# A change to a kernel

A Trainium2 kernel in raw Bass for eight cores. Each change is traced through the code before it is run; then its result is given, and at the end why.

## The inputs

From the reference program:

~~~python
D_MODEL = 1024
BATCH = 8
SEQ = 2048
DEPTH = 4
N_MIXERS = 2
N_A = (DEPTH + 1) // 2
N_B = DEPTH // 2
CONV_WIDTH = 31
POOL_WINDOWS = (2, 4, 8, 16)
N_POOL_GROUPS = len(POOL_WINDOWS)
POOL_GROUP = D_MODEL // N_POOL_GROUPS
D_FF = int(math.ceil(8 * D_MODEL / 3 / 256) * 256)
DN_ALPHA = float((2 * DEPTH) ** 0.25)
DN_BETA = float((8 * DEPTH) ** -0.25)
LN_EPS = 1e-5
kernel_name = "hybrid_conformer_conv_multiscale_pool_deepnorm"
def setup_inputs(seed: int = 0) -> dict:
    key = jax.random.key(seed)
    ks = jax.random.split(key, 24)
    f32 = jnp.float32
    D, C = D_MODEL, POOL_GROUP
    nrm = lambda k, shape, s: (jax.random.normal(k, shape, f32) * s).astype(f32)
    return {
        "x": nrm(ks[0], (BATCH, SEQ, D), 1.0),
        "a_w_in": nrm(ks[1], (N_A, D, 2 * D), D ** -0.5),
        "a_b_in": nrm(ks[2], (N_A, 2 * D), 0.01),
        "a_w_dw": nrm(ks[3], (N_A, CONV_WIDTH, 1, D), CONV_WIDTH ** -0.5),
        "a_b_dw": nrm(ks[4], (N_A, D), 0.01),
        "a_ln_g": 1.0 + nrm(ks[5], (N_A, D), 0.01),
        "a_ln_b": nrm(ks[6], (N_A, D), 0.01),
        "a_w_out": nrm(ks[7], (N_A, D, D), DN_BETA * D ** -0.5),
        "a_b_out": nrm(ks[8], (N_A, D), 0.01),
        "p_w": nrm(ks[9], (N_B, N_POOL_GROUPS, C, C), DN_BETA * C ** -0.5),
        "p_b": nrm(ks[10], (N_B, N_POOL_GROUPS, C), 0.01),
        "p_scale": 1.0 + nrm(ks[11], (N_B, D), 0.01),
        "ffn_w_gate": nrm(ks[12], (DEPTH, D, D_FF), D ** -0.5),
        "ffn_w_up": nrm(ks[13], (DEPTH, D, D_FF), D ** -0.5),
        "ffn_w_down": nrm(ks[14], (DEPTH, D_FF, D), DN_BETA * D_FF ** -0.5),
        "ln1_g": 1.0 + nrm(ks[15], (DEPTH, D), 0.01),
        "ln1_b": nrm(ks[16], (DEPTH, D), 0.01),
        "ln2_g": 1.0 + nrm(ks[17], (DEPTH, D), 0.01),
        "ln2_b": nrm(ks[18], (DEPTH, D), 0.01),
    }
~~~

## The kernel

This version passes the check below. Parts that the changes do not touch are left out, as marked.

~~~python
import contextlib
import numpy as np
import concourse.bass as bass
import concourse.mybir as mybir
from concourse.bass_utils import run_bass_kernel_spmd
F32 = mybir.dt.float32
BF16 = mybir.dt.bfloat16
AF = mybir.ActivationFunctionType
ALU = mybir.AluOpType
D = 1024
SEQ = 2048
NB = 8
DEPTH = 4
DFF = 2816
NJ = DFF // 128
HJ = NJ // 2
KW = 31
ALPHA = float((2 * DEPTH) ** 0.25)
EPS = 1e-5
NT = 512
NP = 2 * NT
# ... lines 22 to 28 stand in the diff
POOL_W = (2, 4, 8, 16)
SELF_WIN = 1000000000
class Sched:
    ENGS = ("pe", "act", "dve", "pool", "sp")
    DMA_LAT = 4.0
    DMA_RATE = 280.0e3
    SEM_LAT = 0.3
    TABLE = 1.28
    SLACK = {"pe": 0.25, "act": 0.1, "dve": 0.1, "pool": 0.0, "sp": 0.0}
    def __init__(self):
# ... lines 39 to 41 left out
        self.last_w = {}
        self.readers = {}
# ... lines 44 to 46 left out
        self.boost = 0.0
    def op(self, eng, fn, reads=(), writes=(), dma=None, dur=0.7, size=0, boost=0.0, table=None, lat=0.0):
        self.items.append((eng, fn, tuple(reads), tuple(writes), dma, dur, size, boost + self.boost, table, lat))
    def plan(self):
        n = len(self.items)
        preds = [set() for _ in range(n)]
        last_w, readers = {}, {}
# ... lines 54 to 74 left out
        for i in range(n - 1, -1, -1):
            it = self.items[i]
            tail = 0.0
            for s in succs[i]:
                same = self.items[s][0] == it[0] and it[4] is None
# ... lines 80 to 90 left out
        table = None
        order = []
        self.when = [0.0] * n
        while len(order) < n:
# ... lines 95 to 110 left out
            if it[8] is not None:
                if it[8] != table:
                    fin += self.TABLE
                table = it[8]
# ... lines 115 to 118 left out
            for s in succs[i]:
                same = self.items[s][0] == e and it[4] is None
                ready[s] = max(ready[s], fin + (0.0 if same else self.SEM_LAT))
# ... lines 122 to 124 left out
        self.order = order
        for i in order:
            self.commit(self.items[i])
    def commit(self, item):
        eng, fn, reads, writes, dma = item[:5]
        idx = len(self.ops[eng])
        deps = []
        for r in reads:
            if r in self.last_w:
                deps.append(self.last_w[r])
        for w in writes:
            if w in self.last_w:
                deps.append(self.last_w[w])
            deps.extend(self.readers.get(w, ()))
        need = {}
        for (sk, val, peng, pidx, pdma) in deps:
            if (not pdma) and peng == eng and dma is None:
                if pidx < idx - SELF_WIN or eng == "pe":
                    continue
            if self.seen[eng].get(sk, 0) >= val:
                continue
            if need.get(sk, 0) < val:
                need[sk] = val
        for sk, val in need.items():
            self.seen[eng][sk] = val
        if dma is None:
# ... lines 151 to 153 left out
        else:
            self.semkeys.add(dma)
            self.dcnt[dma] = self.dcnt.get(dma, 0) + 1
            tick = (dma, 16 * self.dcnt[dma], eng, idx, True)
            inc = (dma, 16)
# ... lines 159 to 165 left out
    def final_wait(self, eng, keys):
        need = {}
        for k in keys:
            t = self.last_w.get(k)
            cands = list(self.readers.get(k, ()))
            if t is not None:
                cands.append(t)
            for (sk, val, *_r) in cands:
                if need.get(sk, 0) < val:
                    need[sk] = val
        self.ops[eng].append((list(need.items()), None, None))
def _columns():
    at = {}
    n = 0
    def add(name, width):
        nonlocal n
        at[name] = n
        n += width
    add("g1", 8 * DEPTH)
# ... lines 185 to 199 stand in the diff
    at["raw"] = n
    for l in range(2):
        add(f"hb{l}", 16)
        add(f"sa{l}", 8)
    add("ag1", 8 * DEPTH)
    add("ab1", 8 * DEPTH)
    add("ag2", 8 * DEPTH)
    add("ab2", 8 * DEPTH)
    at["end"] = n
    return at
COL = _columns()
def build(layers):
    nc = bass.Bass("TRN2", target_bir_lowering=False)
    def dram(name, shape, kind="ExternalInput", dt=F32):
        return nc.dram_tensor(name, list(shape), dt, kind=kind).ap()
    x_d = dram("x", [8, 128, SEQ])
    y_d = dram("y", [8, 128, SEQ], kind="ExternalOutput")
    cst_d = dram("cst", [128, COL["raw"]])
    wgu_d = {L: dram(f"wgu{L}", [NJ, 128, 2048]) for L in layers}
    wd_d = {L: dram(f"wd{L}", [16, 128, HJ * 128]) for L in layers}
# ... lines 220 to 226 stand in the diff
        def sb(name, shape, dt=F32):
            return es.enter_context(nc.sbuf_tensor("sb_" + name, list(shape), dt))
        R = sb("R", [128, 8, SEQ])
        xT = sb("xT", [128, 2, 8, NP], BF16)
# ... lines 231 to 237 stand in the diff
        lnS = sb("lnS", [128, 2, NT])
        lnQ = sb("lnQ", [128, 2, NT])
        lnX = sb("lnX", [128, 2, NT])
        sgF = sb("sgF", [128, 2, NT])
        vbt = sb("vbt", [128, NT])
        tgt = sb("tgt", [128, NT])
        cst = sb("cst", [128, COL["end"]])
        xh = sb("xh", [128, 2, 8, PP])
        fx = sb("fx", [128, 2, 16])
        ps = es.enter_context(nc.psum_tensor("ps", [128, 8, NT], F32))
        Yb = Y[:].bitcast(BF16)
# ... lines 249 to 255 stand in the diff
            return cst[:, o:o + n]
        def RK(c, q, part=None):
            if q < 3:
                return [("R", c, q)]
            return [("R", c, q, p) for p in ((0, 1) if part is None else (part,))]
        def rq(c, q):
            return R[:, c, q * NT:(q + 1) * NT]
        PE_MM = 0.218
        DV = 0.72
        BOOST = 1000.0
        EVICT = 5000.0
        MIX = 200.0
# ... lines 268 to 274 stand in the diff
                                                  op0=ALU.mult),
                 reads=[("C0",)], writes=[("CD", name)], dur=0.2, boost=9 * BOOST)
        def consts():
            for l in range(2):
                derive(f"hb{l}", 16, f"bin{l}", 0.5)
                derive(f"sa{l}", 8, f"scale{l}", 1.0 / ALPHA)
            for k in ("1", "2"):
                derive("ag" + k, 8 * DEPTH, "g" + k, ALPHA)
                derive("ab" + k, 8 * DEPTH, "b" + k, ALPHA)
            S.op("dve", lambda e: e.tensor_tensor(out=col("ab2", 8, 8), in0=col("ab2", 8, 8),
                                                  in1=col("bout1", 0, 8), op=ALU.add),
                 reads=[("C0",), ("CD", "ab2")], writes=[("CD", "ab2")], dur=0.2, boost=8 * BOOST)
            for l in range(2):
                o = 16 * l
                S.op("dve", lambda e, l=l: e.tensor_tensor(out=fx[:, 0, 8 * l:8 * l + 8],
                                                           in0=col(f"scale{l}", 0, 8),
                                                           in1=col(f"pb{l}", 0, 8), op=ALU.mult),
# ... lines 292 to 296 left out
        def flip(k, n=2):
            v = flips.get(k, 0)
            flips[k] = v + 1
            return v % n
        class Ring:
# ... lines 302 to 305 left out
            def load(self, after=()):
                if self.loaded >= len(self.seq):
                    return
                slot = self.loaded % self.depth
                ap, width = self.seq[self.loaded][1:]
                self.loaded += 1
                S.op("pool", lambda e: e.dma_start(out=self.buf[:, slot, 0:width], in_=ap), reads=after,
                     writes=[(self.name, slot)], dma=f"d_{self.name}{slot}", dur=0.6, size=128 * width * 4,
                     boost=EVICT if self.name == "WF" else 0.0)
            def get(self, tag):
                assert self.seq[self.asked][0] == tag, (self.seq[self.asked][0], tag)
                slot = self.asked % self.depth
                self.asked += 1
                return slot
        order = []
        for L in layers:
# ... lines 322 to 325 left out
        for pr, L in order:
# ... lines 327 to 335 left out
        for pr, L in order:
# ... lines 337 to 354 left out
        hT32 = hT[:].bitcast(F32)
        def sums(st):
            if st in (0, 1):
                return (lnS[:, st, :], lnQ[:, st, :], [("LS", st, 0), ("LS", st, 1)], [("LQ", st, 0), ("LQ", st, 1)])
            if st == 2:
                return (hT32[:, 8, :], hT32[:, 9, :], [("HT", 8, 0), ("HT", 8, 1)], [("HT", 9, 0), ("HT", 9, 1)])
            p = st[1]
            return (lnS[:, 1, p * NH:(p + 1) * NH], lnQ[:, 1, p * NH:(p + 1) * NH], [("LS", 1, p)], [("LQ", 1, p)])
        def width(st):
            return NH if isinstance(st, tuple) else NT
        def tt(n):
            return DV if n == NT else 0.42
        def ln_acc(st, c, z, zkeys, z_first=None):
            s_, q_, sk, qk = sums(st)
            n = width(st)
            if c == 0:
                S.op("act", lambda e: e.activation(out=q_, in_=z, func=AF.Square),
                     reads=zkeys, writes=qk, dur=0.65)
                return
            i = flip("lnX")
            S.op("act", lambda e: e.activation(out=lnX[:, i, 0:n], in_=z, func=AF.Square),
                 reads=zkeys, writes=[("LX", i)], dur=0.65)
            if c == 1:
                z0, k0 = z_first
                S.op("dve", lambda e: e.tensor_tensor(out=s_, in0=z0, in1=z, op=ALU.add),
                     reads=list(k0) + list(zkeys), writes=sk, dur=tt(n))
            else:
                S.op("dve", lambda e: e.tensor_tensor(out=s_, in0=s_, in1=z, op=ALU.add),
# ... lines 383 to 388 stand in the diff
            n = width(st)
            def mm(e):
                e.matmul(ps[:, bm, 0:n], onesm, s_, start=True, stop=True)
                return e.matmul(ps[:, bq, 0:n], onesm, q_, start=True, stop=True)
            S.op("pe", mm, reads=sk + qk + [("C0",)], writes=[("PS", bm), ("PS", bq)], dur=1.75 * n / NT)
            i = flip("lnX")
            S.op("act", lambda e: e.activation(out=lnX[:, i, 0:n], in_=ps[:, bm, 0:n], func=AF.Square),
                 reads=[("PS", bm)], writes=[("LX", i)], dur=0.65)
            S.op("act", lambda e: e.activation(out=s_, in_=ps[:, bm, 0:n], func=AF.Copy),
                 reads=[("PS", bm)], writes=sk, dur=0.65)
            S.op("dve", lambda e: e.tensor_tensor(out=q_, in0=ps[:, bq, 0:n], in1=lnX[:, i, 0:n], op=ALU.subtract),
                 reads=[("PS", bq), ("LX", i)], writes=qk, dur=tt(n))
            S.op("act", lambda e: e.activation(out=q_, in_=q_, func=AF.Ln, bias=EPS, scale=1.0),
                 reads=qk, writes=qk, dur=0.7, table="exp")
            S.op("act", lambda e: e.activation(out=q_, in_=q_, func=AF.Exp, scale=-0.5),
                 reads=qk, writes=qk, dur=0.7, table="exp", boost=2 * EVICT)
            for c in range(8):
                z, zk = tiles[c]
                S.op("dve", lambda e, z=z: e.tensor_tensor(out=z, in0=z, in1=s_, op=ALU.subtract),
                     reads=list(zk) + sk, writes=zk, dur=tt(n))
                S.op("dve", lambda e, z=z: e.tensor_tensor(out=z, in0=z, in1=q_, op=ALU.mult),
                     reads=list(zk) + qk, writes=zk, dur=tt(n))
                out(c)
# ... lines 412 to 421 left out
        def to_R(c, q, g, b, keys, part=None):
# ... lines 423 to 428 left out
            S.op("act", lambda e: e.activation(out=R[:, c, lo:hi], in_=R[:, c, lo:hi], func=AF.Identity, bias=b,
                                               scale=g),
                 reads=RK(c, q, part) + [("C0",)] + keys, writes=RK(c, q, part), dur=0.86 if part is None else 0.5)
        def ln1_out(q, L):
            def out(c):
                to_xT(c, q, col("g1", 8 * L + c), col("b1", 8 * L + c))
                to_R(c, q, col("ag1", 8 * L + c), col("ab1", 8 * L + c), [("CD", "ag1"), ("CD", "ab1")])
            return out
        def ln2_out(q, L, part=None):
            lo, hi = span(q, part)
            def out(c):
                if L == DEPTH - 1:
                    to_R(c, q, col("g2", 8 * L + c), col("b2", 8 * L + c), [], part)
                    if c % 2 == 1:
                        S.op("sp", lambda e: e.dma_start(
                            out=y_d[c - 1:c + 1, :, lo:hi].rearrange("c p t -> p c t"),
                            in_=R[:, c - 1:c + 1, lo:hi]),
                            reads=RK(c - 1, q, part) + RK(c, q, part), writes=[("Y_D", c, q, part)],
                            dma=f"d_y{q}_{part}_{c}", dur=0.7, size=(hi - lo) * 1024)
                    return
                if L % 2 == 1:
                    to_xT(c, q, col("g2", 8 * L + c), col("b2", 8 * L + c))
                to_R(c, q, col("ag2", 8 * L + c), col("ab2", 8 * L + c), [("CD", "ag2"), ("CD", "ab2")])
            return out
        def ln2(q, L, st, banks, part=None):
            tiles = r_tiles(q, part)
# ... lines 455 to 457 left out
        def ffn_stage(pr, L):
            def bank():
                return flip("fb", 4)
            def down(c, h, w, wk, part=None):
# ... lines 462 to 466 left out
                def mm(e):
                    ins = None
                    for jj in range(HJ):
                        ins = e.matmul(ps[:, b, 0:n], w[:, jj * 128:(jj + 1) * 128], hT[:, jj, at:at + n],
                                       start=(jj == 0), stop=(jj == HJ - 1))
                    return ins
# ... lines 473 to 477 left out
            def up(hf, jj, h, slot):
                bg, bu = bank(), bank()
                def mm(e, off, b):
                    ins = None
                    for k in range(8):
                        ins = e.matmul(ps[:, b, :], wF[:, slot, off + k * 128:off + (k + 1) * 128],
                                       xT[:, pr, k, h * NT:(h + 1) * NT], start=(k == 0), stop=(k == 7))
                    return ins
# ... lines 486 to 488 left out
                S.op("pe", lambda e: mm(e, 1024, bu), reads=[("WF", slot)] + xk,
                     writes=[("PS", bu), ("FSEQ",)], dur=8 * PE_MM)
                i = flip("sgF")
                S.op("act", lambda e: e.activation(out=sgF[:, i, :], in_=ps[:, bg, :], func=AF.Silu),
                     reads=[("PS", bg)], writes=[("SG", i)], dur=0.65, table="silu", boost=EVICT)
                S.op("dve", lambda e: e.tensor_tensor(out=hT[:, jj, h * NT:(h + 1) * NT], in0=ps[:, bu, :],
                                                      in1=sgF[:, i, :], op=ALU.mult),
                     reads=[("PS", bu), ("SG", i)], writes=[("HT", jj, h)], dur=DV, boost=EVICT)
            for hf in range(2):
                if (pr, L) == LAST and hf == 1:
                    held = []
                    for c in range(8):
                        if c < 5:
                            lo = c * HJ * 128
                            w = xT[:, 0].rearrange("p k n -> p (k n)")[:, lo:lo + HJ * 128]
                            ks = [("XT", 0, k, h) for k in range(lo // NP, (lo + HJ * 128 - 1) // NP + 1)
                                  for h in range(2)]
# ... lines 506 to 512 stand in the diff
                    for h in range(2):
                        for jj in range(HJ):
                            up(hf, jj, h, ringF.get(("gu", pr, L, hf, jj)))
                            ringF.load()
                        for part in ((None,) if h == 0 else (0, 1)):
                            for c in range(8):
                                down(c, h, *held[c], part)
                    continue
                apart = (pr, L) == order[0] and hf == 0
                for hs in ((0,), (1,)) if apart else ((0, 1),):
                    for jj in range(HJ):
                        slot = ringF.get(("gu", pr, L, hf, jj))
                        for h in hs:
                            up(hf, jj, h, slot)
                        ringF.load()
                for c in range(8):
                    slot = ringF.get(("d", pr, L, hf, c))
                    for h in range(2):
                        down(c, h, wF[:, slot, 0:HJ * 128], [("WF", slot)])
# ... lines 532 to 540 stand in the diff
            bv, bg = bk["in"]
            def mm(e, off, b):
                ins = None
                for k in range(8):
                    ins = e.matmul(ps[:, b, :], wM[:, slot, off + k * 128:off + (k + 1) * 128],
                                   xT[:, pr, k, h * NT:(h + 1) * NT], start=(k == 0), stop=(k == 7))
                return ins
            xk = [("XT", pr, k, h) for k in range(8)]
            S.op("pe", lambda e: mm(e, 0, bv), reads=[("WM", slot)] + xk, writes=[("PS", bv)], dur=8 * PE_MM)
            S.op("pe", lambda e: mm(e, 1024, bg), reads=[("WM", slot)] + xk, writes=[("PS", bg)], dur=8 * PE_MM)
            S.op("act", lambda e: e.activation(out=vbt[:], in_=ps[:, bv, :], func=AF.Identity,
                                               bias=col(f"hb{l}", c), scale=0.5),
                 reads=[("PS", bv), ("CD", f"hb{l}")], writes=[("VB",)], dur=0.74)
            S.op("act", lambda e: e.activation(out=tgt[:], in_=ps[:, bg, :], func=AF.Tanh,
# ... lines 555 to 564 stand in the diff
            i = flip("x4", NX4)
            b = bk["cv"]
            y, yk = yt[0][c], yt[2][c]
            if L == 0 and q < 2:
                wt = wF[:, c // 2, (c % 2) * 1024:(c % 2 + 1) * 1024].rearrange("p (m k) -> p m k", k=32)
                wk = [("WF", c // 2)]
            else:
                iw = flip("w4")
                wt = w4[:, iw, :, :]
# ... lines 574 to 612 stand in the diff
                if c % 2 == 0:
                    slot = ringM.get(("out", q, L, c // 2))
                b = bk["o"][c % 2]
                def mm(e, b=b, slot=slot, c=c):
# ... lines 617 to 630 stand in the diff
        def pool_head(q, L):
            S.op("dve", lambda e: e.tensor_copy(out=xh[:, q % 2, :, :], in_=R[:, :, (q + 1) * NT - PP:(q + 1) * NT]),
                 reads=[k for c in range(8) for k in RK(c, q)], writes=[("XH", q % 2)], dur=0.25)
            W = NT + PP
            for g in range(4):
                w = POOL_W[g]
                i = g % 2
# ... lines 638 to 644 stand in the diff
                    S.op("dve", lambda e, t=t, cs=cs: e.tensor_copy(out=t[:, :, 0:PP], in_=xh[:, (q - 1) % 2, cs, :]),
                         reads=[("XH", (q - 1) % 2)], writes=pk, dur=0.2)
                S.op("act", lambda e, t=t, cs=cs: e.activation(
                    out=t[:, :, PP:W], in_=R[:, cs, q * NT:(q + 1) * NT], func=AF.Copy),
                    reads=rk + pk, writes=pk, dur=1.1)
                n = W
                sh = 1
                for _ in range(g + 1):
                    n -= sh
                    S.op("dve", lambda e, t=t, n=n, sh=sh: e.tensor_tensor(
                        out=t[:, :, 0:n], in0=t[:, :, 0:n], in1=t[:, :, sh:sh + n], op=ALU.add),
                        reads=pk, writes=pk, dur=1.28)
                    sh *= 2
                o = PP - (w - 1)
                yk = [("Y", 2 * g), ("Y", 2 * g + 1)]
                S.op("dve", lambda e, t=t, cs=cs, o=o, w=w: e.scalar_tensor_tensor(
                    out=Yb[:, cs, 0:NT], in0=t[:, :, o:o + NT], scalar=1.0 / w,
# ... lines 662 to 671 left out
        def pool_out(q, L, st, banks):
            l = L // 2
            tiles = r_tiles(q)
            slot = ringM.get(("p", q, L))
            for c in range(8):
                b = 6 + c % 2
                g, m = divmod(c, 2)
                def mm(e, b=b, g=g, m=m):
                    ins = None
                    for kk in range(2):
                        o = ((g * 2 + m) * 2 + kk) * 128
                        ins = e.matmul(ps[:, b, :], wM[:, slot, o:o + 128], Yb[:, 2 * g + kk, 0:NT],
                                       start=(kk == 0), stop=(kk == 1))
                    return ins
# ... lines 686 to 695 left out
        def first_load(q, eng="sp", after=()):
            for cp in range(4):
                S.op(eng, lambda e, cp=cp: e.dma_start(
# ... lines 699 to 701 left out
                    boost=BOOST * (4 - q))
# ... lines 703 to 711 left out
        def mixer_stage(pr, L):
            q0, q1 = 2 * pr, 2 * pr + 1
            def ins(c, qs, first):
                slot = ringM.get(("in", L, c))
                for q in qs:
                    conv_in(q, L, c, slot, first if q == 0 else USUAL)
                ringM.load()
            if L == 0 and pr == 0:
                first_cast(q0)
                first_cast(q1)
                for c in range(8):
                    ins(c, (q0, q1), FREE)
                    if c in (3, 5):
                        q = 2 if c == 3 else 3
                        first_load(q, "pool", [("UD", L, c, q0)])
                        first_cast(q)
                    if c >= 2:
                        conv_taps(q0, L, c - 2, FREE, Y_HT)
                for c in (6, 7):
                    conv_taps(q0, L, c, FREE, Y_HT)
                conv_mid(q0, L, FREE, Y_HT)
                for c in range(8):
                    if c < EARLY_IN:
                        ins(c, (2, 3), USUAL)
                    conv_taps(q1, L, c, USUAL, Y_OWN)
                for _ in range(NWF):
                    ringF.load()
                conv_out(q0, L, FREE, Y_HT)
                for c in range(EARLY_IN, NEXT_IN):
                    ins(c, (2, 3), USUAL)
                conv_mid(q1, L, USUAL, Y_OWN)
                conv_out(q1, L, USUAL, Y_OWN)
                for c in range(NEXT_IN, 8):
                    ins(c, (2, 3), USUAL)
            elif L % 2 == 0:
                if L:
                    ln2(q0, L - 1, 0, (6, 7))
                    ln2(q1, L - 1, 1, (6, 7))
                    for c in range(8):
                        ins(c, (q0, q1), USUAL)
                for q in (q0, q1):
                    for c in range(8):
                        conv_taps(q, L, c, USUAL, Y_OWN)
                    conv_mid(q, L, USUAL, Y_OWN)
                    conv_out(q, L, USUAL, Y_OWN)
# ... lines 757 to 759 left out
                pool_head(q0, L)
                pool_out(q0, L, 0, (4, 5))
                pool_head(q1, L)
                pool_out(q1, L, 1, (4, 5))
        for q in range(2):
            first_load(q)
        consts()
        ringM.load()
        ringM.load([("R", 4, 0), ("R", 6, 0)])
        ringM.load([("R", 2, 1)])
        for pr, L in order:
            S.boost = MIX
            mixer_stage(pr, L)
            S.boost = 0.0
            ffn_stage(pr, L)
        S.boost = MIX
        ln2(0, DEPTH - 1, 0, (4, 5))
        ln2(1, DEPTH - 1, 1, (4, 5))
        ln2(2, DEPTH - 1, 0, (6, 7))
        ln2(3, DEPTH - 1, (1, 0), (4, 5), 0)
        ln2(3, DEPTH - 1, (1, 1), (6, 7), 1)
        S.plan()
        S.final_wait("sp", [("Y_D", c, q, p) for q in range(4) for c in (1, 3, 5, 7)
                            for p in ((None,) if q < 3 else (0, 1))])
        sems = {k: es.enter_context(nc.semaphore(f"s_{k}")) for k in sorted(S.semkeys)}
# ... lines 785 to 789 left out
            def matmul(self, *a, **k):
                r = self.e.matmul(*a, **k)
                if self.first is None:
                    self.first = r
                return r
        def run(name, e):
            for waits, fn, inc in S.ops[name]:
                waits = list(waits)
# ... lines 798 to 800 left out
                for sk, val in waits:
                    e.wait_ge(sems[sk], val)
                if fn is not None:
                    if name == "pe":
                        px = FirstIns(e)
                        ins = fn(px)
                        first = px.first
                    else:
                        ins = fn(e)
# ... lines 810 to 812 left out
                    ins.then_inc(sems[inc[0]], inc[1])
        @block.tensor
        def _(e):
            run("pe", e)
        @block.scalar
        def _(e):
            run("act", e)
        @block.vector
        def _(e):
            run("dve", e)
        @block.gpsimd
        def _(e):
            run("pool", e)
        @block.sync
        def _(e):
            run("sp", e)
    return nc
def _cols8(v):
    return np.asarray(v, np.float32).reshape(-1, 128).T
def _prep(inputs, layers):
    f = lambda a: np.ascontiguousarray(np.asarray(a, dtype=np.float32))
    m = {}
    cst = np.zeros((128, COL["raw"]), np.float32)
    def put(name, v):
        cst[:, COL[name]:COL[name] + v.shape[1]] = v
    put("g1", _cols8(f(inputs["ln1_g"]).reshape(-1)))
# ... lines 839 to 855 stand in the diff
    m["cst"] = cst
    for L in layers:
        l = L // 2
        wg = f(inputs["ffn_w_gate"][L]).reshape(8, 128, NJ, 128).transpose(2, 1, 0, 3).reshape(NJ, 128, 1024)
        wu = f(inputs["ffn_w_up"][L]).reshape(8, 128, NJ, 128).transpose(2, 1, 0, 3).reshape(NJ, 128, 1024)
        m[f"wgu{L}"] = np.ascontiguousarray(np.concatenate([wg, wu], axis=2))
        wd = f(inputs["ffn_w_down"][L]).reshape(2, HJ, 128, 8, 128).transpose(0, 3, 2, 1, 4)
        m[f"wd{L}"] = np.ascontiguousarray(wd).reshape(16, 128, HJ * 128)
# ... lines 864 to 870 stand in the diff
            m[f"wp{L}"] = np.ascontiguousarray(wp).reshape(128, 2048)
    return m
_CACHE = {}
def _get_nc(layers):
    key = tuple(layers)
    if key not in _CACHE:
        _CACHE[key] = build(list(layers))
    return _CACHE[key]
def _run(inputs, x, layers):
    common = _prep(inputs, layers)
    nc = _get_nc(layers)
    in_maps = []
    for b in range(NB):
        mm = dict(common)
        mm["x"] = np.ascontiguousarray(x[b].T).reshape(8, 128, SEQ)
        in_maps.append(mm)
    res = run_bass_kernel_spmd(nc, in_maps, core_ids=list(range(NB)))
    ys = [np.asarray(r["y"], dtype=np.float32).reshape(D, SEQ).T for r in res.results]
    return np.ascontiguousarray(np.stack(ys, axis=0))
# ... lines 890 to 892 left out
~~~

## The check

Each version is built for the chip and then run in the instruction-level simulator with its race detector on. The run must end, and the outputs must be finite and agree with the reference within bounds. A version can fail by a data race, a semaphore race, a deadlock, NaN or inf, wrong values, a read of memory that it has not written, or a refusal by the build. The simulator fills memory that was never written with NaN and refuses most reads of bytes that still belong to an earlier tile.

## Change 1, to the kernel above

~~~diff
--- before.py
+++ after.py
@@ -22,7 +22,7 @@
 NH = NT // 2
 UP = 32
 PP = 16
-XW = NT + 28
+XW = NH + 12
 NWF = 4
 NWM = 3
 NX4 = 3
@@ -185,15 +185,16 @@
     add("b1", 8 * DEPTH)
     add("g2", 8 * DEPTH)
     add("b2", 8 * DEPTH)
-    add("sel", 32)
+    add("sel", 16)
     add("ones", 128)
+    add("same", 128)
     add("invc", 16)
     for l in range(2):
         add(f"bin{l}", 16)
-        add(f"lag{l}", 256)
-        add(f"bdw{l}", 8)
-        add(f"lng{l}", 8)
-        add(f"lnb{l}", 8)
+        add(f"lag{l}", 512)
+        add(f"bdw{l}", 16)
+        add(f"lng{l}", 16)
+        add(f"lnb{l}", 16)
         add(f"bout{l}", 8)
         add(f"scale{l}", 8)
         add(f"pb{l}", 8)
@@ -220,7 +221,7 @@
     win_d = {L: dram(f"win{L}", [8, 128, 2048]) for L in (0, 2)}
     wout_d = {L: dram(f"wout{L}", [4, 128, 2048]) for L in (0, 2)}
     wp_d = {L: dram(f"wp{L}", [128, 2048]) for L in (1, 3)}
-    ud = {L: dram(f"ud{L}", [8, 128, SEQ], kind="Internal", dt=BF16) for L in (0, 2)}
+    ud = {L: dram(f"ud{L}", [2, 8, 128, SEQ // 2], kind="Internal", dt=BF16) for L in (0, 2)}
     S = Sched()
     es = contextlib.ExitStack()
     with es:
@@ -231,7 +232,7 @@
         hT = sb("hT", [128, HJ, NP], BF16)
         wF = sb("wF", [128, NWF, 2048], BF16)
         wM = sb("wM", [128, NWM, 2048], BF16)
-        x4 = sb("x4", [128, NX4, 4, XW], BF16)
+        x4 = sb("x4", [128, NX4, 8, XW], BF16)
         w4 = sb("w4", [128, 2, 32, 32], BF16)
         ust = sb("ust", [128, 3, NT], BF16)
         Y = sb("Y", [128, 8, NT])
@@ -249,7 +250,8 @@
         pw = x4[:, 0:2].rearrange("p i g w -> p (i g w)").bitcast(F32).rearrange(
             "p (i c w) -> p i c w", i=2, c=2)
         onesm = cst[:, COL["ones"]:COL["ones"] + 128]
-        sel32 = cst[:, COL["sel"]:COL["sel"] + 32]
+        samem = cst[:, COL["same"]:COL["same"] + 128]
+        sel16 = cst[:, COL["sel"]:COL["sel"] + 16]
         invc = cst[:, COL["invc"]:COL["invc"] + 16]
         def col(name, i=0, n=1):
             o = COL[name] + i
@@ -268,7 +270,7 @@
         EARLY_IN = 5
         NEXT_IN = 7
         S.op("sp", lambda e: e.dma_start(out=cst[:, 0:COL["raw"]], in_=cst_d), writes=[("C0",)],
-             dma="d_cst", size=480000, dur=0.6, boost=3.5 * BOOST)
+             dma="d_cst", size=128 * 4 * COL["raw"], dur=0.6, boost=3.5 * BOOST)
         def derive(name, n, src, mul, plus=None):
             dst = col(name, 0, n)
             S.op("dve", lambda e: e.tensor_scalar(out=dst, in0=col(src, 0, n), scalar1=mul, scalar2=None,
@@ -383,6 +385,39 @@
                      reads=sk + list(zkeys), writes=sk, dur=tt(n))
             S.op("dve", lambda e: e.tensor_tensor(out=q_, in0=q_, in1=lnX[:, i, 0:n], op=ALU.add),
                  reads=qk + [("LX", i)], writes=qk, dur=tt(n))
+        def phase_finish(st, tiles, banks, out):
+            bm, bq = banks
+            s_, q_, sk, qk = sums(st)
+            for t, k in ((s_, sk), (q_, qk)):
+                S.op("dve", lambda e, t=t: e.tensor_tensor(out=t[:, 0:NH], in0=t[:, 0:NH], in1=t[:, NH:NT],
+                                                           op=ALU.add), reads=k, writes=k, dur=tt(NH))
+            s_, q_ = s_[:, 0:NH], q_[:, 0:NH]
+            def mm(e):
+                e.matmul(ps[:, bm, 0:NH], samem, s_, start=True, stop=True)
+                return e.matmul(ps[:, bq, 0:NH], samem, q_, start=True, stop=True)
+            S.op("pe", mm, reads=sk + qk + [("C0",)], writes=[("PS", bm), ("PS", bq)], dur=0.9)
+            i = flip("lnX")
+            S.op("act", lambda e: e.activation(out=lnX[:, i, 0:NH], in_=ps[:, bm, 0:NH], func=AF.Square),
+                 reads=[("PS", bm)], writes=[("LX", i)], dur=0.45)
+            S.op("act", lambda e: e.activation(out=s_, in_=ps[:, bm, 0:NH], func=AF.Copy),
+                 reads=[("PS", bm)], writes=sk, dur=0.45)
+            S.op("dve", lambda e: e.tensor_tensor(out=q_, in0=ps[:, bq, 0:NH], in1=lnX[:, i, 0:NH],
+                                                  op=ALU.subtract),
+                 reads=[("PS", bq), ("LX", i)], writes=qk, dur=tt(NH))
+            S.op("act", lambda e: e.activation(out=q_, in_=q_, func=AF.Ln, bias=EPS, scale=1.0),
+                 reads=qk, writes=qk, dur=0.45, table="exp")
+            S.op("act", lambda e: e.activation(out=q_, in_=q_, func=AF.Exp, scale=-0.5),
+                 reads=qk, writes=qk, dur=0.45, table="exp", boost=2 * EVICT)
+            sw = s_.unsqueeze(1).to_broadcast([128, 2, NH])
+            qw = q_.unsqueeze(1).to_broadcast([128, 2, NH])
+            for c in range(8):
+                z, zk = tiles[c]
+                zw = z.rearrange("p (b n) -> p b n", b=2)
+                S.op("dve", lambda e, zw=zw: e.tensor_tensor(out=zw, in0=zw, in1=sw, op=ALU.subtract),
+                     reads=list(zk) + sk, writes=zk, dur=DV)
+                S.op("dve", lambda e, zw=zw: e.tensor_tensor(out=zw, in0=zw, in1=qw, op=ALU.mult),
+                     reads=list(zk) + qk, writes=zk, dur=DV)
+                out(c)
         def ln_finish(st, tiles, banks, out):
             bm, bq = banks
             s_, q_, sk, qk = sums(st)
@@ -506,7 +541,7 @@
                         else:
                             k = 2 * (c - 5)
                             w = Yb[:, k:k + 2, :].rearrange("p k n -> p (k n)")[:, 0:HJ * 128]
-                            ks = [("Y", k), ("Y", k + 1)]
+                            ks = [("Y", k), ("YD", k), ("Y", k + 1), ("YD", k + 1)]
                         S.op("pool", lambda e, w=w, c=c: e.dma_start(out=w, in_=wd_d[L][hf * 8 + c]),
                              writes=ks, dma=f"d_held{c}", dur=0.6, size=128 * HJ * 128 * 4)
                         held.append((w, ks))
@@ -532,9 +567,10 @@
                     ringF.load()
         USUAL = {"in": (4, 5), "cv": 6, "o": (6, 7), "ln": (6, 7), "st": 0, "st1": 1}
         FREE = {"in": (0, 1), "cv": 2, "o": (2, 3), "ln": (2, 3), "st": 2, "st1": 2}
-        Y_OWN = ([Y[:, c, :] for c in range(8)], [Yb[:, c, 0:NT] for c in range(8)], [[("Y", c)] for c in range(8)])
-        Y_HT = ([hT32[:, c, :] for c in range(8)], [hT[:, c, 0:NT] for c in range(8)],
-                [[("HT", c, 0), ("HT", c, 1)] for c in range(8)])
+        Y_OWN = ([Y[:, c, :] for c in range(8)], [Yb[:, c, :] for c in range(8)],
+                 [[("Y", c), ("YD", c)] for c in range(8)], "d_yo")
+        Y_HT = ([hT32[:, c, :] for c in range(8)], [hT[:, c, :] for c in range(8)],
+                [[("HT", c, 0), ("HT", c, 1)] for c in range(8)], "d_yh")
         def conv_in(q, L, c, slot, bk):
             l = L // 2
             pr, h = divmod(q, 2)
@@ -555,10 +591,14 @@
                                                bias=col(f"hb{l}", 8 + c), scale=0.5),
                  reads=[("PS", bg), ("CD", f"hb{l}")], writes=[("TG",)], dur=0.74, table="silu")
             i = flip("ust", 3)
-            S.op("dve", lambda e: e.scalar_tensor_tensor(out=ust[:, i, :], in0=tgt[:], scalar=1.0, in1=vbt[:],
-                                                         op0=ALU.add, op1=ALU.mult),
+            S.op("dve", lambda e: e.scalar_tensor_tensor(
+                out=ust[:, i, :].rearrange("p (f n) -> p n f", f=2),
+                in0=tgt[:].rearrange("p (n f) -> p n f", f=2), scalar=1.0,
+                in1=vbt[:].rearrange("p (n f) -> p n f", f=2), op0=ALU.add, op1=ALU.mult),
                  reads=[("TG",), ("VB",)], writes=[("US", i)], dur=DV)
-            S.op("sp", lambda e: e.dma_start(out=ud[L][c, :, q * NT:(q + 1) * NT], in_=ust[:, i, :]),
+            S.op("sp", lambda e: e.dma_start(
+                out=ud[L][:, c, :, q * NH:(q + 1) * NH].rearrange("f p n -> p f n"),
+                in_=ust[:, i, :].rearrange("p (f n) -> p f n", f=2)),
                  reads=[("US", i)], writes=[("UD", L, c, q)], dma=f"d_us{i}", dur=0.45, size=131072, lat=1.0)
         def conv_taps(q, L, c, bk, yt):
             l = L // 2
@@ -574,39 +614,53 @@
                 wk = [("W4", iw)]
             if not (L == 0 and q == 1):
                 S.op("dve", lambda e: e.tensor_tensor(
-                    out=wt, in0=sel32.unsqueeze(1).to_broadcast([128, 32, 32]),
-                    in1=col(f"lag{l}", 32 * c, 32).unsqueeze(2).to_broadcast([128, 32, 32]), op=ALU.mult),
+                    out=wt.rearrange("p m (k f) -> p m k f", f=2),
+                    in0=sel16.unsqueeze(1).unsqueeze(3).to_broadcast([128, 32, 16, 2]),
+                    in1=col(f"lag{l}", 64 * c, 64).rearrange("p (m f) -> p m f", f=2).unsqueeze(2).to_broadcast(
+                        [128, 32, 16, 2]), op=ALU.mult),
                     reads=[("C0",)], writes=wk, dur=1.25)
             if q == 0:
-                S.op("dve", lambda e: e.memset(x4[:, i, :, 0:32], 0.0), writes=[("X4", i, s) for s in range(4)],
+                S.op("dve", lambda e: e.memset(x4[:, i, :, 0:16], 0.0), writes=[("X4", i, s) for s in range(8)],
                      dur=0.15)
-            for s in range(4):
-                o = q * NT - 28 - s
+            for s in range(8):
+                f, o = s // 4, q * NH - 12 - s % 4
                 z = max(0, -o)
-                src = ud[L][c, :, o + z:o + XW].rearrange("(g p) w -> p g w", g=4)
-                S.op("sp", lambda e, s=s, z=z, src=src: e.dma_start(out=x4[s * 32:(s + 1) * 32, i, :, z:XW],
+                src = ud[L][f, c, :, o + z:o + XW].rearrange("(g p) w -> p g w", g=8)
+                S.op("sp", lambda e, s=s, z=z, src=src: e.dma_start(out=x4[s * 16:(s + 1) * 16, i, :, z:XW],
                                                                     in_=src),
                      reads=[("UD", L, c, q)] + ([("UD", L, c, q - 1)] if q else []), writes=[("X4", i, s)],
-                     dma=f"d_x4_{i}_{s}", dur=0.55, size=138240, lat=3.0)
+                     dma=f"d_x4_{i}", dur=0.55, size=68608, lat=3.0)
             def mm(e):
                 ins = None
-                for m in range(8):
-                    for g in range(4):
-                        ins = e.matmul(ps[g * 32:(g + 1) * 32, b, :], wt[:, m * 4 + g, :],
-                                       x4[:, i, g, 28 - 4 * m:28 - 4 * m + NT], start=(m == 0), stop=(m == 7))
+                for h in range(2):
+                    for m in range(4):
+                        for g in range(4):
+                            ins = e.matmul(ps[g * 32:(g + 1) * 32, b, h * NH:(h + 1) * NH], wt[:, m * 8 + 2 * g + h, :],
+                                           x4[:, i, 2 * g + h, 12 - 4 * m:12 - 4 * m + NH],
+                                           start=(m == 0), stop=(m == 3))
                 return ins
-            S.op("pe", mm, reads=[("X4", i, s) for s in range(4)] + wk, writes=[("PS", b)], dur=1.9)
-            S.op("act", lambda e: e.activation(out=y, in_=ps[:, b, :], func=AF.Identity,
-                                               bias=col(f"bdw{l}", c), scale=1.0),
-                 reads=[("PS", b), ("C0",)], writes=yk, dur=0.74)
+            S.op("pe", mm, reads=[("X4", i, s) for s in range(8)] + wk, writes=[("PS", b)], dur=1.1)
+            for h in range(2):
+                S.op("act", lambda e, h=h: e.activation(out=y[:, h * NH:(h + 1) * NH], in_=ps[:, b, h * NH:(h + 1) * NH],
+                                                        func=AF.Identity, bias=col(f"bdw{l}", 2 * c + h), scale=1.0),
+                     reads=[("PS", b), ("C0",)], writes=yk[h:h + 1], dur=0.48)
             ln_acc(bk["st"], c, y, yk, (yt[0][0], yt[2][0]))
         def conv_mid(q, L, bk, yt):
             l = L // 2
             def out(c):
-                S.op("act", lambda e: e.activation(out=yt[1][c], in_=yt[0][c], func=AF.Silu,
-                                                   bias=col(f"lnb{l}", c), scale=col(f"lng{l}", c)),
-                     reads=yt[2][c] + [("C0",)], writes=yt[2][c], dur=0.86, table="silu")
-            ln_finish(bk["st"], [(yt[0][c], yt[2][c]) for c in range(8)], bk["ln"], out)
+                y, yb, (tk, dk) = yt[0][c], yt[1][c], yt[2][c]
+                for h in range(2):
+                    S.op("act", lambda e, h=h: e.activation(
+                        out=yb[:, h * NH:(h + 1) * NH], in_=y[:, h * NH:(h + 1) * NH], func=AF.Silu,
+                        bias=col(f"lnb{l}", 2 * c + h), scale=col(f"lng{l}", 2 * c + h)),
+                        reads=[tk, ("C0",)] if h == 0 else [tk, dk, ("C0",)], writes=[tk], dur=0.5, table="silu")
+                step = yb.ap[0][0]
+                for f in range(2):
+                    src = bass.AP(yb.tensor, yb.offset + f * step, [[2 * step, 64], [NH, 2], [1, NH]])
+                    S.op("sp", lambda e, f=f, src=src: e.dma_start(
+                        out=yb[:, NT + f * NH:NT + (f + 1) * NH], in_=src),
+                        reads=[tk], writes=[dk], dma=f"{yt[3]}{c}_{f}", dur=0.55, size=65536)
+            phase_finish(bk["st"], [(yt[0][c], yt[2][c]) for c in range(8)], bk["ln"], out)
         def conv_out(q, L, bk, yt):
             tiles = r_tiles(q)
             for c in range(8):
@@ -617,14 +671,15 @@
                     ins = None
                     for k in range(8):
                         o = (c % 2) * 1024 + k * 128
-                        ins = e.matmul(ps[:, b, :], wM[:, slot, o:o + 128], yt[1][k], start=(k == 0), stop=(k == 7))
+                        ins = e.matmul(ps[:, b, :], wM[:, slot, o:o + 128], yt[1][k][:, NT:NP], start=(k == 0), stop=(k == 7))
                     return ins
-                S.op("pe", mm, reads=[("WM", slot)] + [k for ks in yt[2] for k in ks], writes=[("PS", b)],
+                S.op("pe", mm, reads=[("WM", slot)] + [ks[1] for ks in yt[2]], writes=[("PS", b)],
                      dur=8 * PE_MM)
                 if c % 2 == 1:
                     ringM.load()
-                S.op("dve", lambda e, b=b, c=c: e.tensor_tensor(out=rq(c, q), in0=rq(c, q), in1=ps[:, b, :],
-                                                                op=ALU.add),
+                rv = rq(c, q).rearrange("p (n f) -> p n f", f=2)
+                S.op("dve", lambda e, b=b, rv=rv: e.tensor_tensor(
+                    out=rv, in0=rv, in1=ps[:, b, :].rearrange("p (f n) -> p n f", f=2), op=ALU.add),
                      reads=[("PS", b), *RK(c, q)], writes=[*RK(c, q)], dur=DV)
                 ln_acc(bk["st1"], c, tiles[c][0], tiles[c][1], tiles[0])
             ln_finish(bk["st1"], tiles, bk["ln"], ln1_out(q, L))
@@ -638,7 +693,7 @@
                 t = pw[:, i, :, :]
                 cs = slice(2 * g, 2 * g + 2)
                 rk = [*RK(2 * g, q), *RK(2 * g + 1, q)]
-                pk = [("X4", i, s) for s in range(4)]
+                pk = [("X4", i, s) for s in range(8)]
                 if q == 0:
                     S.op("dve", lambda e, t=t: e.memset(t[:, :, 0:PP], 0.0), writes=pk, dur=0.2)
                 else:
@@ -839,17 +894,28 @@
     put("b1", _cols8(f(inputs["ln1_b"]).reshape(-1)))
     put("g2", _cols8(f(inputs["ln2_g"]).reshape(-1)))
     put("b2", _cols8(f(inputs["ln2_b"]).reshape(-1)))
-    put("sel", np.tile(np.eye(32, dtype=np.float32), (4, 1)))
+    put("sel", np.tile(np.eye(16, dtype=np.float32), (8, 1)))
     put("ones", np.full((128, 128), 1.0 / D, np.float32))
+    put("same", np.tile(np.eye(2, dtype=np.float32) / D, (64, 64)))
     put("invc", np.tile(1.0 / np.arange(1, 17, dtype=np.float32), (128, 1)))
     for l in range(2):
         put(f"bin{l}", _cols8(inputs["a_b_in"][l]))
-        lag = np.zeros((32, D), np.float32)
-        lag[0:KW] = f(inputs["a_w_dw"][l])[::-1, 0, :]
-        put(f"lag{l}", lag.reshape(8, 4, 8, 4, 32).transpose(1, 4, 2, 0, 3).reshape(128, 256))
-        put(f"bdw{l}", _cols8(inputs["a_b_dw"][l]))
-        put(f"lng{l}", _cols8(inputs["a_ln_g"][l]))
-        put(f"lnb{l}", _cols8(inputs["a_ln_b"][l]))
+        taps = np.zeros((33, D), np.float32)
+        taps[1:KW + 1] = f(inputs["a_w_dw"][l])[::-1, 0, :]
+        lag = np.zeros((2, 4, 16, 8, 4, 8, 2), np.float32)
+        for par in range(2):
+            for s in range(4):
+                for j in range(4):
+                    for ph in range(2):
+                        k = ph - par + 2 * (4 * j + s)
+                        lag[par, s, :, :, j, :, ph] = taps[k + 1].reshape(8, 8, 16).transpose(2, 0, 1)
+        put(f"lag{l}", lag.reshape(128, 512))
+        def halves(v):
+            v = np.asarray(v, np.float32).reshape(8, 4, 2, 16).transpose(1, 3, 0, 2)
+            return np.repeat(v.reshape(64, 16), 2, axis=0)
+        put(f"bdw{l}", halves(inputs["a_b_dw"][l]))
+        put(f"lng{l}", halves(inputs["a_ln_g"][l]))
+        put(f"lnb{l}", halves(inputs["a_ln_b"][l]))
         put(f"bout{l}", _cols8(inputs["a_b_out"][l]))
         put(f"scale{l}", _cols8(inputs["p_scale"][l]))
         put(f"pb{l}", _cols8(f(inputs["p_b"][l]).reshape(-1)))
@@ -864,7 +930,7 @@
         if L % 2 == 0:
             win = f(inputs["a_w_in"][l]).reshape(8, 128, 2, 8, 128).transpose(3, 1, 2, 0, 4)
             m[f"win{L}"] = np.ascontiguousarray(win).reshape(8, 128, 2048)
-            wo = f(inputs["a_w_out"][l]).reshape(8, 128, 4, 2, 128).transpose(2, 1, 3, 0, 4)
+            wo = f(inputs["a_w_out"][l]).reshape(8, 4, 2, 16, D).transpose(0, 1, 3, 2, 4).reshape(8, 128, 4, 2, 128).transpose(2, 1, 3, 0, 4)
             m[f"wout{L}"] = np.ascontiguousarray(wo).reshape(4, 128, 2048)
         else:
             wp = f(inputs["p_w"][l]).reshape(4, 2, 128, 2, 128).transpose(2, 0, 3, 1, 4)
~~~

### Trace

1. Hunks in order.
   - `XW` goes from 540 to 268.
   - `_columns`: `sel` 16, new `same` 128, `lag` 512, and `bdw`, `lng`, `lnb` 16 each.
   - `ud` is split by phase.
   - `x4` becomes [128,3,8,268].
   - `samem` and `sel16` views appear, and the cst DMA size changes (planning only).
   - New `phase_finish`.
   - The held `ks` gain `YD` keys.
   - `Y_OWN` and `Y_HT` get full rows and a semaphore prefix.
   - `conv_in` deinterleaves `ust` and stores two phases.
   - `conv_taps`: eight loads per slot on one semaphore `d_x4_{i}`, half-width matmuls, two evacuations.
   - `conv_mid`: two Silus and two SBUF-to-SBUF DMAs per tile.
   - `conv_out` reads columns NT:NP.
   - `pool_head` keys go to 8, and the host packing changes.

2. Tap geometry. For s=5, q=1: f=1, o=256-12-1=243, and the source is 243..510. The matmul for m=3 starts at column 0, giving input index q*256-4m-s%4+n. The lag is ph-par+2(4j+s), from -1 to 31. `taps[0]` and `taps[32]` stay zero, and the host uses `taps[k + 1]`. For q=0 the largest z is 15, and the memset covers columns 0:16. The weight column m*8+2g+h matches lag axes (j, group, ph). This closes.

3. Channel order. PSUM partition 32g+2k+f, half h, holds channel 32g+16h+k, phase f. `halves` gives rows (g,k) repeated twice and column 2c+h. The DMA sends source row 2p+f, half h, to row 2p+h, so channels become (g,k,h). The `wo` transpose uses that order. The residual add reads PSUM as (f n) and R as (n f). `samem` sums the same parity over 64 rows after the two halves are added, 1024 channels in all. Values agree.

4. Does the second PSUM start destroy the first half? With h outer, half 0 finishes in all four quadrants before `start` for h=1. By the Trainium skill's PSUM page, the first matmul of a group clears bits, not data. Half 0 survives.

5. Does in-place Silu damage unread input? h=0 reads bytes 0..1023 and writes 0..511. h=1 reads 1024..2047 and writes 512..1023, after h=0 through `tk`. The DMAs write 1024..2047 after h=1, through `reads=[tk]` and the readers of `dk`. `conv_out` reads `ks[1]`, last written by the second DMA, which itself waits for the first. The held load names both keys. This holds.

6. Pool scratch: `x4[:, 0:2]` is 4288 bf16 = 2144 fp32, so w=536 against the needed 528. Each i spans exactly one slot of 8*268, so the keys cover it.

7. Shared semaphore `d_x4_{i}`. PE waits for all eight loads, a multiple of 128, which is sound. At q=1, c=0 the slot is 8%3=2, used by c=2 and c=5 of q=0. The last writer of `("X4",2,0)` has value 144 if its loads are committed in s order. SP had only waited on the DVE memset there, so its `seen` does not cover 144. `need` therefore holds 144, while loads 9 to 16 are mutually unordered. Any of them can meet it. The later PE wait protects the data, but the wait itself is ambiguous. The left-out lines 159 to 165 and 798 to 800 could alter how it is emitted. This suspicion stays open as a semaphore race, reached only if the build succeeds.

8. The hand-built source [64,2,256] against the destination [128,256]: 32768 elements each, flat order equal. The partition step is in dim 0 only. Whether the builder demands equal shapes is not shown, so nothing is rested on it.

9. SBUF space, bytes per partition.
   - R 65536, xT 32768, hT 22528: 120832.
   - wF 16384, wM 12288: 149504.
   - x4 3*8*268*2=12864: 162368.
   - w4 4096, ust 3072, Y 16384: 185920.
   - lnS, lnQ, lnX, sgF 16384: 202304.
   - vbt and tgt 4096: 206400.
   - xh 1024, fx 128: 207552.

10. The cst width. The four norm vectors take 128; sel, ones, same and invc take 16+128+128+16=288; each l takes 16+512+48+24=600, so 1200. `raw` is 1616. The derived part is 48+128=176, so `end`=1792 columns = 7168 bytes. The total is 214720.

11. Check against the passing code: raw was 128+176+640=944, and 944*512=483328 agrees with its `size=480000`, so no column is missing. Its end was 1120 columns = 4480 bytes. With x4 at 12960 the old total is 207648+4480=212128.

12. The Trainium skill's SBUF page gives 224 KiB active less 16 KiB for the DMA descriptor scratch, about 208 KiB = 212992 bytes. The old kernel fits with 864 bytes to spare. The new one grows by 2688-96=2592 and stands 1728 bytes over. Is anything freed meanwhile? All `sb` tensors are entered on one ExitStack and live together, and no hunk removes or shrinks another. Nothing offsets the growth.

13. Ranking: the allocation excess is met first, while the kernel is being built, and does not depend on a schedule. The partial waits on `d_x4_{i}` come next, should the builder's real limit be somewhat larger than 208 KiB. The layout arithmetic looks right. The forecast is a build refusal for lack of SBUF space.

Verdict before the run: the build refuses it (chance of passing: 17 in 100).

### Result

The version was refused by the build.

~~~text
AssertionError: ran out of SBUF while allocating tensor sb_cst (dt.float32[128, 1792]); need 7168B, have 6432B (base=222912, top=229344)
  line 947, in _run: nc = _get_nc(layers)
  line 943, in _get_nc: _CACHE[key] = build(list(layers))
  line 245, in build: cst = sb("cst", [128, COL["end"]])
  line 229, in sb: return es.enter_context(nc.sbuf_tensor("sb_" + name, list(shape), dt))
~~~

## Trying a fix

Steps 9 to 12 found it: `sb_cst` needs 7168 bytes, 6432 remain, and `xh` and `fx` follow, so 1888 are missing. Packing `lag` and `sel` as bf16 frees 2080 without changing bf16 weights. Step 7's partial `d_x4_{i}` waits get one semaphore per load.

~~~diff
--- before.py
+++ after.py
@@ -186,5 +186,5 @@
     add("g2", 8 * DEPTH)
     add("b2", 8 * DEPTH)
-    add("sel", 16)
+    add("sel", 8)
     add("ones", 128)
     add("same", 128)
@@ -192,5 +192,5 @@
     for l in range(2):
         add(f"bin{l}", 16)
-        add(f"lag{l}", 512)
+        add(f"lag{l}", 256)
         add(f"bdw{l}", 16)
         add(f"lng{l}", 16)
@@ -252,5 +252,6 @@
         onesm = cst[:, COL["ones"]:COL["ones"] + 128]
         samem = cst[:, COL["same"]:COL["same"] + 128]
-        sel16 = cst[:, COL["sel"]:COL["sel"] + 16]
+        cstb = cst[:].bitcast(BF16)
+        sel16 = cstb[:, 2 * COL["sel"]:2 * COL["sel"] + 16]
         invc = cst[:, COL["invc"]:COL["invc"] + 16]
         def col(name, i=0, n=1):
@@ -614,8 +615,10 @@
                 wk = [("W4", iw)]
             if not (L == 0 and q == 1):
+                lo = 2 * COL[f"lag{l}"] + 64 * c
+                lagc = cstb[:, lo:lo + 64]
                 S.op("dve", lambda e: e.tensor_tensor(
                     out=wt.rearrange("p m (k f) -> p m k f", f=2),
                     in0=sel16.unsqueeze(1).unsqueeze(3).to_broadcast([128, 32, 16, 2]),
-                    in1=col(f"lag{l}", 64 * c, 64).rearrange("p (m f) -> p m f", f=2).unsqueeze(2).to_broadcast(
+                    in1=lagc.rearrange("p (m f) -> p m f", f=2).unsqueeze(2).to_broadcast(
                         [128, 32, 16, 2]), op=ALU.mult),
                     reads=[("C0",)], writes=wk, dur=1.25)
@@ -630,5 +633,5 @@
                                                                     in_=src),
                      reads=[("UD", L, c, q)] + ([("UD", L, c, q - 1)] if q else []), writes=[("X4", i, s)],
-                     dma=f"d_x4_{i}", dur=0.55, size=68608, lat=3.0)
+                     dma=f"d_x4_{i}_{s}", dur=0.55, size=68608, lat=3.0)
             def mm(e):
                 ins = None
@@ -895,5 +898,9 @@
     put("g2", _cols8(f(inputs["ln2_g"]).reshape(-1)))
     put("b2", _cols8(f(inputs["ln2_b"]).reshape(-1)))
-    put("sel", np.tile(np.eye(16, dtype=np.float32), (8, 1)))
+    def pack(v):
+        u = np.ascontiguousarray(v, np.float32).view(np.uint32)
+        u = (u + 0x7FFF + ((u >> 16) & 1)) >> 16
+        return u.astype(np.uint16).view(np.float32)
+    put("sel", pack(np.tile(np.eye(16, dtype=np.float32), (8, 1))))
     put("ones", np.full((128, 128), 1.0 / D, np.float32))
     put("same", np.tile(np.eye(2, dtype=np.float32) / D, (64, 64)))
@@ -910,5 +917,5 @@
                         k = ph - par + 2 * (4 * j + s)
                         lag[par, s, :, :, j, :, ph] = taps[k + 1].reshape(8, 8, 16).transpose(2, 0, 1)
-        put(f"lag{l}", lag.reshape(128, 512))
+        put(f"lag{l}", pack(lag.reshape(128, 512)))
         def halves(v):
             v = np.asarray(v, np.float32).reshape(8, 4, 2, 16).transpose(1, 3, 0, 2)
~~~

`end` falls to 1272 columns, 5088 bytes, so `cst`, `xh` and `fx` end at 229152, under the top of 229344. Host rounding gives the weights that the bf16 output `wt` held before. Twelve more semaphores than in the passing kernel serve the loads. The main risk is hidden behind the allocation: the hand-built source in `conv_mid` may be refused for its shape or its dtype. Chance of passing: 66 in 100.

The patched version passed the check.

The patch cures the fault: the tables take 2080 bytes less and the allocation goes through. The patched version was not run on a chip. It gives up the semaphore shared by a slot's loads, `dma=f"d_x4_{i}"`. No run tested that hunk alone, so neither its need nor the partial wait is proven. The pass also shows that the hand-built source in `conv_mid` is accepted. No further place needs mending.

## Why change 1 failed

The deciding rule is capacity: tensors that live together on the one ExitStack must fit between the scratch and the top of the partition. The scratch comes from the Trainium skill's SBUF page, and the exact limit from the message. Before the change the narrower tables kept the sum at 212128 bytes, 704 under the usable 212832. The 96 bytes taken from `x4` could not offset the wider tables.

On a chip. The build refuses this version, so no program exists and nothing reaches a chip.

The trace in hindsight. The cause was found. Steps 9, 10 and 12 decide it, and their sum of 214720 recounts. Step 12 has two wrong margins, because it took 212992 as the limit: "864 bytes to spare" is 704 and "1728 bytes over" is 1888. The message's 6432 remaining bytes on top of step 9's 206400 give a usable 212832. The result settles the doubt about the builder's real limit: it is slightly below 208 KiB.

Step 7's partial wait on `d_x4_{i}` rested partly on left-out lines and was never run: the build refused the version that had it, and the patched version gives each load its own semaphore. Whether the checker would have reported it stays open. The patched version's pass answers step 8's question: the source [64,2,256] is accepted against the destination [128,256].

To carry over. When a change adds or widens a tensor in a kernel near the SBUF limit, add up all tensors that live together in bytes per partition and compare the sum with 224 KiB less the 16 KiB scratch. The builder's own limit can lie slightly below that, and a wider tensor can outweigh a small saving elsewhere.
